# A change to a kernel

A Trainium2 kernel in raw Bass for eight cores. Each change is traced through the code before it is run; then its result is given, and at the end why.

## The inputs

From the reference program:

~~~python
D_MODEL = 1024
BATCH = 16
SEQ = 256
DEPTH = 2
DEC_BATCH = 8
DEC_SEQ = 1024
PAST_LEN = 512
GRID_W = 64
N_EVEN = (DEPTH + 1) // 2
N_ODD = DEPTH // 2
D_MIX = D_MODEL
D_FF = 4 * D_MODEL
EPS = 1e-6
GLA_HEADS = 4
GLA_DK_HEAD = (D_MODEL // 2) // GLA_HEADS
GLA_DV_HEAD = (3 * D_MODEL // 4) // GLA_HEADS
GLA_DK = GLA_HEADS * GLA_DK_HEAD
GLA_DV = GLA_HEADS * GLA_DV_HEAD
GLA_LOWRANK = 16
GLA_TAU = 16.0
GLA_CHUNK = 64
FNET_WIDTH = D_MIX - GLA_DV
FNET_GROUPS = 4
FNET_GROUP_DIM = FNET_WIDTH // FNET_GROUPS
EV_SIZES = (GLA_DK, GLA_DK, GLA_DV, GLA_DV, GLA_LOWRANK, GLA_LOWRANK, FNET_WIDTH)
EV_IN = sum(EV_SIZES)
GMLP_WIDTH = D_MIX // 2
GMLP_GROUPS = 4
GMLP_GROUP_DIM = GMLP_WIDTH // GMLP_GROUPS
GMLP_CHUNK = 128
CONV_WIDTH = D_MIX - GMLP_WIDTH
CONV_K = 3
OD_SIZES = (2 * GMLP_WIDTH, CONV_WIDTH, CONV_WIDTH, CONV_WIDTH)
OD_IN = sum(OD_SIZES)
N_MOD = 6
kernel_name = "hybrid_diffusion_gla_fnet_gmlp_shortconv_step"
def setup_inputs(seed: int = 0) -> dict:
    key = jax.random.key(seed)
    ks = iter(jax.random.split(key, 40))
    nrm = lambda shape, s: jax.random.normal(next(ks), shape, jnp.float32) * s
    D = D_MODEL
    st_shape = (DEC_BATCH, N_EVEN, GLA_HEADS, GLA_DK_HEAD, GLA_DV_HEAD)
    return {
        "x_prompt": nrm((BATCH, SEQ, D), 1.0),
        "x_sample": nrm((DEC_BATCH, DEC_SEQ, D), 1.0),
        "state_gla_fwd": nrm(st_shape, 0.5),
        "state_gla_bwd": nrm(st_shape, 0.5),
        "c": nrm((DEC_BATCH, D), 1.0),
        "c_ctx": nrm((D,), 1.0),
        "ada_w": nrm((DEPTH, D, N_MOD * D), 0.5 * D ** -0.5),
        "ada_b": nrm((DEPTH, N_MOD * D), 0.02),
        "norm_mix_g": 1.0 + nrm((DEPTH, D), 0.02),
        "norm_ffn_g": 1.0 + nrm((DEPTH, D), 0.02),
        "ffn_w1": nrm((DEPTH, D, D_FF), D ** -0.5),
        "ffn_w2": nrm((DEPTH, D_FF, D), D_FF ** -0.5),
        "ev_w_in": nrm((N_EVEN, D, EV_IN), D ** -0.5),
        "ev_w_out": nrm((N_EVEN, D_MIX, D), D_MIX ** -0.5),
        "gla_w2_f": nrm((N_EVEN, GLA_LOWRANK, GLA_DK), GLA_LOWRANK ** -0.5),
        "gla_b2_f": nrm((N_EVEN, GLA_DK), 0.5),
        "gla_w2_b": nrm((N_EVEN, GLA_LOWRANK, GLA_DK), GLA_LOWRANK ** -0.5),
        "gla_b2_b": nrm((N_EVEN, GLA_DK), 0.5),
        "gla_norm_g": 1.0 + nrm((N_EVEN, GLA_DV_HEAD), 0.02),
        "od_w_in": nrm((N_ODD, D, OD_IN), D ** -0.5),
        "od_w_out": nrm((N_ODD, D_MIX, D), D_MIX ** -0.5),
        "gmlp_ws": nrm((N_ODD, GMLP_GROUPS, GMLP_CHUNK, GMLP_CHUNK), GMLP_CHUNK ** -0.5),
        "gmlp_b": 1.0 + nrm((N_ODD, GMLP_GROUPS, GMLP_CHUNK), 0.02),
        "conv_w": nrm((N_ODD, CONV_K, CONV_WIDTH), CONV_K ** -0.5),
        "final_norm_g": 1.0 + nrm((D,), 0.02),
    }
~~~

## The kernel

This version passes the check below. Parts that the changes do not touch are left out, as marked.

~~~python
import contextlib
import numpy as np
import concourse.bass as bass
import concourse.mybir as mybir
from concourse.bass_utils import run_bass_kernel_spmd
F32 = mybir.dt.float32
BF16 = mybir.dt.bfloat16
AF = mybir.ActivationFunctionType
ALU = mybir.AluOpType
NCORES = 8
D = 1024
NSLOT = 3
T_ALL = 1536
NMB = 3
EPS = 1e-6
MO = (2, 0, 1)
XP = (2, 0, 1)
def _consts():
# ... lines 19 to 25 left out
    cb = np.zeros((128, CB_W2), np.float32)
# ... lines 27 to 56 left out
CB_ID, CB_TRI, CB_MASK, CB_CS, CB_W2, CB_WST, CB_N = 0, 128, 384, 640, 896, 1920, 2432
# ... lines 58 to 64 left out
        self.at = {k: (i + 1) * step for i, k in enumerate(order or [])}
    def done(self, key):
        self.count += self.step
        if self.fixed:
            assert self.at[key] == self.count, (key, self.at[key], self.count)
        else:
            assert key not in self.at, key
            self.at[key] = self.count
        return self.sem, self.step
# ... lines 74 to 78 left out
    def wait_ge(self, event, key):
        value = event.at[key]
        if self.passed.get(event, 0) >= value:
            return
        if self.due:
            self.engine.wait_ge(*self.due)
        self.passed[event] = value
        self.due = (event.sem, value)
# ... lines 87 to 95 left out
def build():
# ... lines 97 to 101 left out
    x_d = din("xT", [NMB, 128, 8, 512])
# ... lines 103 to 106 left out
    wst_d = din("wst", [128, 512])
# ... lines 108 to 123 left out
    with contextlib.ExitStack() as es:
        def sb(name, shape, dt=F32):
            return es.enter_context(nc.sbuf_tensor("sb_" + name, list(shape), dt))
        def event(name, order=None, step=1):
            return Event(nc, es, name, order, step)
# ... lines 129 to 132 left out
        B = sb("B", [128, 8256], BF16)
        hT = sb("hT", [128, 8, T_ALL], BF16)
        slots = [sb("slot%d" % i, [128, 8192], BF16) for i in range(NSLOT)]
        cb = sb("cb", [128, CB_N], BF16)
        SR = sb("SR", [128, 2, 2, 192])
        pp = sb("pp", [128, PP_N])
        onesb = sb("onesb", [128, 128], BF16)
        cst = sb("cst", [128, 2])
# ... lines 141 to 144 left out
        lnr = sb("lnr", [128, 512])
# ... lines 146 to 151 left out
        xT = [xall[:, XP[m]] for m in range(NMB)]
# ... lines 153 to 214 left out
        acc = [B[:, (3 + i) * 1024:(4 + i) * 1024].bitcast(F32) for i in range(3)]
# ... lines 216 to 218 left out
        in_slot = [[] for _ in range(NSLOT)]
# ... lines 220 to 247 left out
        for i, key in enumerate(late):
# ... lines 249 to 265 left out
        def step_of(h, d, g, jj):
            s, blk = loc(d, g)
            return h * 6 + SORD.index(s), (jj if d == 0 else 1 - jj), blk
# ... lines 269 to 283 left out
        EVO = [(m, oc) for m in MO for oc in range(8)]
        TR_AFTER = {(2, 7): (0, 1, 2, 3), (0, 2): (4,), (0, 3): (5,), (0, 4): (6,), (0, 5): (7,)}
        JORD = [4 * m + k for m in MO for k in range(4)]
        GM_AFTER = {(2, 1): 7, (2, 3): 8, (2, 5): 9, (2, 7): 10, (0, 1): 11}
        PARTS = (slice(0, 320), slice(320, 512))
# ... lines 289 to 296 stand in the diff
            else:
                SQ1 += [(n, m, b * 4 + o, 0) for b in range(2) for m in MO for o in range(4)]
        SQ1 += [(4, LASTB, 4 + o, 1) for o in range(4)]
        def direct(n, m, c):
            return n == 4 and c >= (4 if m == LASTB else 7)
        ADDS = [u for u in SQ1 if u[2] and not direct(*u[:3])]
        RING = [u for u in SQ1 if not direct(*u[:3])]
        sq_at = {u: i for i, u in enumerate(RING)}
        def last_add(n, m):
            return [u for u in ADDS if u[:2] == (n, m)][-1]
        SHARED = (4, 5, 6)
        FIN = [(m, c, 0) for m in MO for c in range(8)] + [(LASTB, c, 1) for c in range(8)]
        def shared(m, c):
            return m != MO[0] and c in SHARED
        def sq_tile(n, m, c, part):
            if direct(n, m, c):
                return hT[:, c - 4 if m == LASTB else 4 + MO.index(m), 0:512]
            return sqf[sq_at[n, m, c, part] % 3]
        def sum_tile(n, m):
            if (n, m) == (4, LASTB):
                return hT[:, 6, 0:512]
            return sums[(n * 3 + MO.index(m)) % 2]
        d_pp, d_cb, d_cbw, d_wst, d_gbs = (landing("d_" + nm, [nm]) for nm in ("pp", "cb", "cbw", "wst", "gbs"))
        d_x = {m: [landing("d_x%d_%d" % (m, i), ["x"]) for i in range(4 if m == 2 else 2)] for m in range(3)}
        d_x2 = {m: [landing("d_xb%d_%d" % (m, i), [m]) for i in range(2)] for m in range(3)}
        d_w = [landing("d_slot%d" % i, [nm for nm in in_slot[i] if W[nm][2] is not None and nm != "dft"]) for i in range(NSLOT)]
        d_dft = landing("d_dft", ["dft"])
        d_ck = [landing("d_ck%d" % c, ["ada", "rows"]) for c in range(8)]
# ... lines 325 to 331 stand in the diff
        H_ACT = [(n, m, c) for n in range(4) for m in MO for c in range(8) if not (n == 0 and m == 2)]
        a_h = event("a_h", H_ACT)
        a_sg = event("a_sg", [u for m in MO for u in ([("a", j) for j in range(4 * m, 4 * m + 4)] +
                                                      [("b", g) for g in (2 * m, 2 * m + 1)])])
        a_q = event("a_q", [u[1:] for u in FILL if u[0] == "q"])
# ... lines 337 to 348 left out
        v_set = event("v_set", range(5))
# ... lines 350 to 373 left out
        RES += [("f", 1, 1, LASTB, 4 + o, 1) for o in range(4)]
# ... lines 375 to 383 left out
        a_g = event("a_g", [u[1:] for u in SQ1 if u[0] == 4 and shared(*u[1:3])])
        p_sp = event("p_sp", [(G, n, blk) for G in GS for n in range(2) for blk in range(2)
                              if not (n == 0 and SORD[G % 6] >= 4)])
        p_ac = event("p_ac", ADDS)
        p_sx = event("p_sx", [(G, blk) for G in GS if SORD[G % 6] >= 4 for blk in range(2)])
        t_ck = event("t_ck")
        t_st, t_ada, t_lr, t_fin, t_sg, t_xcs, t_q, t_k, t_v, t_a, t_b, t_tr, t_u, t_sc, t_o = (
            event("t_" + nm) for nm in ("st", "ada", "lr", "fin", "sg", "xcs", "q", "k", "v", "a", "b", "tr", "u", "sc", "o"))
        t_og, t_dft, t_out, t_w1, t_w2, t_gbc, t_z, t_gu, t_gv, t_gm = (
            event("t_" + nm) for nm in ("og", "dft", "out", "w1", "w2", "gbc", "z", "gu", "gv", "gm"))
        PE, ACT, DVE, POOL, SP = (Queue(e) for e in (nc.tensor, nc.scalar, nc.vector, nc.gpsimd, nc.sync))
        psum = {}
        slot_end = {}
        class Banks:
# ... lines 398 to 400 left out
            def take(self, key, event_, done_key):
# ... lines 402 to 406 left out
                psum[key] = psf[bank]
                return psum[key]
        emptied = {}
        main, aux = Banks(range(6)), Banks((6, 7))
        def parts_of(l, hf, b, m):
            return 2 if (l, hf, b, m) == (1, 1, 1, LASTB) else 1
# ... lines 413 to 419 left out
        def x_done(m, c):
            return d_x[m][c // (2 if m == 2 else 4)], "x"
        def slot_of(name):
            return slots[W[name][0]]
        def loaded(name):
            return d_w[W[name][0]], name
        def tensor_program():
            mm = nc.tensor.matmul
            def stat0(m, c):
                if c == 0:
                    aux.take(("st", 0, m), a_ln, (0, m, 0))
                PE.wait_ge(a_sq, (0, m, c))
                i = SQ0.index((0, m, c)) % 8
                PE(mm(psum["st", 0, m][:], onesb[:], B[:, i * 512:(i + 1) * 512], start=c == 0, stop=c == 7)).then_inc(*t_st.done((0, m, c)))
            def stat(n, m, part=0):
                ps = aux.take(("st", n, m, part), a_ln, (n, m, part))
                cs = cols(n, m, 7, part)
                PE.wait_ge(p_ac, last_add(n, m))
                i = PE(mm(ps[:, cs], onesb[:], sum_tile(n, m)[:, cs], start=True, stop=n < 4))
                for c in range(8):
                    if direct(n, m, c):
                        PE.wait_ge(a_sq, (n, m, c, part))
                        i = PE(mm(ps[:, cs], onesb[:], sq_tile(n, m, c, part)[:, cs], start=False, stop=c == 7))
                i.then_inc(*t_st.done((n, m, part)))
            def ada(l, b):
# ... lines 445 to 448 left out
                PE.wait_ge(a_sc, 0)
                for oc in range(8):
                    for kc in range(8):
                        i = PE(mm(ps[:, oc * 2:oc * 2 + 2], w[:, kc, oc * 128:(oc + 1) * 128], scT[:, kc * 2:kc * 2 + 2],
# ... lines 453 to 455 left out
            def channels(out, w, col, ncol, n, m):
                for kc in range(8):
                    PE.wait_ge(*h_done(n, m, kc))
                    i = PE(mm(out, w[:, kc, col:col + ncol], hT[:, kc, msl(m)], start=kc == 0, stop=kc == 7))
                return i
            def tokens(out, w, col, ncol, n, j):
                for kc in range(8):
# ... lines 463 to 468 stand in the diff
            wE = slots[2][:, 0:6400].rearrange("p (k n) -> p k n", k=8)
            wC, wG = wE[:, :, 0:288], wE[:, :, 288:800]
            wGb = slots[0][:, 0:2048].rearrange("p (k n) -> p k n", k=8)
            FIRST = [("lr", 2), ("fin", 2, 0), ("fin", 2, 1), ("sg", 8), ("sg", 9), ("sg", 10)]
# ... lines 473 to 475 left out
            for kc in range(8):
                ps = aux.take(("ck", kc), v_pm, kc)
                w = slots[kc // 4][:, kc % 4 * 2048:(kc % 4 + 1) * 2048].rearrange("p (k n) -> p k n", k=8)
                PE.wait_ge(d_ck[kc], "rows")
                PE.wait_ge(a_sc, 0)
                for b in range(2):
                    for k in range(8):
# ... lines 483 to 488 stand in the diff
                    if u[0] == "lr":
                        i = PE(mm(ps[0:32, :], wC[:, kc, 0:32], h, start=kc == 0, stop=kc == 7))
                    elif u[0] == "fin":
                        i = PE(mm(ps[:], wC[:, kc, 32 + u[2] * 128:160 + u[2] * 128], h, start=kc == 0, stop=kc == 7))
                    else:
                        i = PE(mm(ps[:], hT[:, kc, tsl(u[1])], wG[:, kc, :], start=kc == 0, stop=kc == 7))
                    if kc == 7 and u[0] == "lr":
                        i.then_inc(*t_lr.done(2))
                    elif kc == 7 and u[0] == "fin":
# ... lines 498 to 513 stand in the diff
                    channels(ps[0:32, :], wC, 0, 32, 0, m).then_inc(*t_lr.done(m))
                for c2 in range(2):
                    unit += 1
                    next_unit()
                    if m != 2:
# ... lines 519 to 527 left out
                for j in xcs_of(m):
# ... lines 529 to 532 left out
                    PE.wait_ge(d_cb, "cb")
                    for c2 in range(2):
# ... lines 535 to 539 left out
                        i_ = PE(mm(ps[:, c2 * 256:(c2 + 1) * 256], lt, cs64, start=True, stop=True))
# ... lines 541 to 556 left out
            def fill(u):
                kind = u[0]
                if kind == "q":
                    _, h, m = u
                    ps = quick.take(u, a_q, (h, m))
                    channels(ps[:], head_weight(h), 0, 128, 0, m).then_inc(*t_q.done((h, m)))
                elif kind == "k":
                    _, h, m = u
                    ps = quick.take(u, v_k, (h, m))
                    channels(ps[:], head_weight(h), 128, 128, 0, m).then_inc(*t_k.done((h, m)))
                elif kind == "v":
                    _, h, g = u
# ... lines 569 to 575 left out
                elif kind == "gs":
                    _, sq_, c2 = u
                    d256 = slots[2][:, 7168:8192].rearrange("p (j k n) -> p j k n", j=2, k=2)
                    ps = quick.take(u, *((a_gs, sq_) if c2 else (v_gs, sq_)))
                    PE.wait_ge(v_xcs, 11)
                    for jj in range(2):
                        for k in range(2):
                            i = PE(mm(ps[:, 0:256], xcs[:, 8 + 2 * sq_ + jj, c2, k * 128:(k + 1) * 128], d256[:, jj, k, :],
# ... lines 584 to 586 left out
                elif kind == "gl":
                    c2 = u[1]
                    dv = slots[1][:].rearrange("p (k j t) -> p k j t", k=2, j=8)
                    for par in range(2):
# ... lines 591 to 593 left out
                        for jq in range(4):
                            for k in range(2):
                                i = PE(mm(ps[:], xcs[:, par * 4 + jq, c2, k * 128:(k + 1) * 128], dv[:, k, par * 4 + jq, :],
# ... lines 597 to 648 left out
            def scores(h, g):
                ps = quick.take(("sc", h, g), v_msk, (h, g))
                for jj in range(2):
                    for d in range(2):
                        s, blk = loc(d, g)
                        o = jj * 256 + d * 128
                        PE.wait_ge(v_qe, h * 6 + SORD.index(s))
# ... lines 656 to 658 left out
            def outputs(h, g):
                par = h % 2
                at = ats[P2.index((h, g)) % 2]
# ... lines 662 to 722 left out
            def ffn(l):
                n = 1 + 2 * l
                for hf in range(2):
# ... lines 726 to 738 left out
                    for b in range(2):
                        name = ("w2", l, hf, b)
                        w = v3(slot_of(name), 16, 512)
                        for mi, m in enumerate(MO):
                            for part in range(parts_of(l, hf, b, m)):
                                for o in range(4):
# ... lines 745 to 747 left out
                                    cs = cols(n + 1, m, b * 4 + o, part) if hf else slice(0, 512)
                                    ps = main.take(("w2",) + key, v_res, ("f",) + key)
                                    PE.wait_ge(*loaded(name))
                                    for kc in range(16):
                                        PE.wait_ge(v_sqr, (l, hf, kc // 8, m, kc % 8))
                                        i = PE(mm(ps[:, cs], w[:, kc, o * 128:(o + 1) * 128], aT[:, kc, msl(m)][:, cs],
# ... lines 754 to 758 left out
            def ffn_stats(l, p):
                n = 2 + 2 * l
                if p in ((17, 22) if l else (18, 22)):
                    stat(n, MO[(p - 17) // 4])
                if l and p == 26:
                    stat(n, MO[2])
            for e, (m, oc) in enumerate(EVO):
                if e in (12, 20):
                    stat(1, MO[(e - 12) // 8])
# ... lines 768 to 772 left out
            for mi, m in enumerate(MO):
                for oc in range(8):
                    if mi == 0 and oc == 5:
                        stat(2, MO[2])
# ... lines 777 to 792 left out
            def spatial(j):
                ps = main.take(("gm", j), v_ga, j)
                PE.wait_ge(a_v1, j)
                PE.wait_ge(d_wst, "wst")
                for g in range(4):
                    i = PE(mm(ps[:, g * 128:(g + 1) * 128], v1[:, j, g * 128:(g + 1) * 128], wsT(g), start=True, stop=True))
# ... lines 799 to 805 left out
            for e, (m, oc) in enumerate(EVO):
                if e in (12, 20):
                    stat(3, MO[(e - 12) // 8])
# ... lines 809 to 812 left out
            stat(4, MO[2], 1)
        tensor_program()
        def gpsimd_program():
            dma = nc.gpsimd.dma_start
            def load(name):
                slot, n, src = W[name]
                at = in_slot[slot].index(name)
                if at:
                    POOL.wait_ge(*slot_end[in_slot[slot][at - 1]])
                POOL(dma(out=slots[slot][:, 0:n], in_=src)).then_inc(*d_w[slot].done(name))
# ... lines 823 to 830 stand in the diff
                POOL(dma(out=slots[c // 4][:, c % 4 * 2048:(c % 4 + 1) * 2048], in_=adp_d[c])).then_inc(*d_ck[c].done("ada"))
                POOL(dma(out=slots[2][:, c * 800:(c + 1) * 800], in_=evE_d[c])).then_inc(*d_ck[c].done("rows"))
            load("evGb")
# ... lines 834 to 842 stand in the diff
                h, s = head_of(G)
                par = h % 2
                k = 0 if s < 4 else s - 3
                for n in range(2):
                    for blk, (d, g) in enumerate(blocks(s)):
# ... lines 848 to 850 left out
                        if s >= 4:
                            state = SC[:, d, :]
                            POOL.wait_ge(v_st, (G, 0, blk))
                        else:
                            state = SL[d][(2 * s + n) % 3]
                            if s == 0 and n == 0:
                                POOL.wait_ge(d_s0[d], h)
                            else:
                                G1, n1, b1 = step_of(h, d, g if n else (g - 1 if d == 0 else g + 1), 1 - (j % 2))
                                POOL.wait_ge(v_st, (G1, n1, b1))
                        if h >= 2:
                            POOL.wait_ge(t_o, (h - 2, g))
                        if s == 0 and n == 0:
                            POOL(nc.gpsimd.tensor_copy(spv[par][:, d, j, :], state)).then_inc(*p_sp.done((G, n, blk)))
                            continue
                        dec, ready = decay(G, n, blk, d)
                        POOL.wait_ge(a_eb, ready)
                        scaled(spv[par][:, d, j, :], state, dec).then_inc(*p_sp.done((G, n, blk)))
                        if s >= 4:
                            POOL.wait_ge(v_st, (G, 1, blk))
                            col = blk * 256 + (127 + 128 * n if d == 0 else 128 * (1 - n))
                            scaled(St[k][d], St[k][d], eb[G % 3][:, col:col + 1]).then_inc(*p_sx.done((G, blk)))
            for it in range(3, NG + 3):
                carried_states(it - 3)
                if it == 5:
                    load(("ada", 0, 3))
                elif it == 11:
# ... lines 878 to 907 stand in the diff
                nonlocal at
                while names[at] != name:
                    load(names[at])
                    at += 1
                load(name)
                at += 1
            load(names[0])
            load(names[2])
            add_all(1, slice(0, 22))
            load(names[1])
            at = 3
            add_all(1, slice(22, 24))
            loads_to(("w2", 0, 1, 1))
            add_all(2, slice(0, 11))
            loads_to("odH")
            add_all(2, slice(11, 22))
            loads_to("odUV")
            add_all(2, slice(22, 24))
            loads_to(("w1", 1, 0, 1))
            add_all(3, slice(0, 22))
            loads_to(("w2", 1, 0, 0))
            add_all(3, slice(22, 24))
            loads_to(("w2", 1, 1, 1))
            add_all(4, slice(0, 24))
            for m, c, part in FIN:
                if shared(m, c):
                    cs = cols(4, m, 7, part)
                    POOL.wait_ge(a_root, (4, m, part))
                    POOL.wait_ge(a_g, (m, c, part))
                    POOL(nc.gpsimd.tensor_tensor(out=xT[m][:, c, cs], in0=xT[m][:, c, cs], in1=rstd[:, cs],
                                                 op=ALU.mult)).then_inc(*p_y.done((m, c, part)))
        def decay(G, n, blk, d):
            h, s = head_of(G)
            if n == 0:
                G1 = G - 1
                b1 = [i for i, (dd, _) in enumerate(blocks(s - 1)) if dd == d][0]
                jj = 1 if d == 0 else 0
            else:
                G1, b1, jj = G, blk, (0 if d == 0 else 1)
            col = b1 * 256 + jj * 128 + (127 if d == 0 else 0)
            return eb[G1 % 3][:, col:col + 1], G1
# ... lines 949 to 954 stand in the diff
            def reload(m):
                for i in range(2):
                    SP(dma(out=xT[m][:, 4 * i:4 * i + 4, :], in_=x_d[m, :, 4 * i:4 * i + 4, :])).then_inc(*d_x2[m][i].done(m))
            for G in GS:
                h, s = head_of(G)
                if s == 4 and h == 2:
                    SP.wait_ge(*slot_end["evH01"])
                    SP(dma(out=slots[1][:].bitcast(F32), in_=dft_d)).then_inc(*d_dft.done("dft"))
                if s >= 4:
                    for blk, (d, g) in enumerate(blocks(s)):
                        SP.wait_ge(p_sx, (G, blk))
                        SP(dma(out=ns_d[d][s - 4, h], in_=St[s - 3][d])).then_inc(*d_ns[s - 4][d].done(h))
                if s == 3 and h < 3:
                    for blk, (d, g) in enumerate(blocks(s)):
                        SP.wait_ge(v_st, (G, 0, blk))
                        SP.wait_ge(p_sp, (G, 0, blk))
                    for d in range(2):
                        SP(dma(out=SL[d][0], in_=s0_d[d][h + 1])).then_inc(*d_s0[d].done(h + 1))
            SP.wait_ge(t_o, (2, 3))
            SP.wait_ge(p_sp, (17, 1, 1))
            reload(2)
            reload(0)
            SP.wait_ge(t_o, (3, 3))
            SP.wait_ge(p_sp, (23, 1, 1))
            reload(1)
            SP(dma(out=gbt, in_=gbs_d)).then_inc(*d_gbs.done("gbs"))
            def wait_y(m, chunks, part):
                for c in chunks:
                    SP.wait_ge(p_y if shared(m, c) else v_y, (m, c, part))
            for m in MO[:2]:
                for c in range(1, 8, 2):
                    wait_y(m, (c - 1, c), 0)
                    SP(dma(out=y_d[m, :, c - 1:c + 1, :], in_=xT[m][:, c - 1:c + 1, :])).then_inc(*d_y.done((m, c)))
            for part, cs in enumerate(PARTS):
                for c in (3, 7):
                    wait_y(LASTB, range(c - 3, c + 1), part)
                    SP(dma(out=y_d[LASTB, :, c - 3:c + 1, cs], in_=xT[LASTB][:, c - 3:c + 1, cs])).then_inc(*d_y.done((LASTB, c, part)))
            for k in range(2):
                for d in range(2):
                    SP.wait_ge(d_ns[k][d], 3)
            SP.wait_ge(d_y, (MO[2], 7, 1))
            SP.flush()
        def scalar_program():
            def act(out, in_, func, **kw):
                return ACT(nc.scalar.activation(out=out, in_=in_, func=func, **kw))
            def square0(m, c):
                i = SQ0.index((0, m, c))
                if i >= 8:
                    ACT.wait_ge(t_st, SQ0[i - 8])
                i %= 8
                act(B[:, i * 512:(i + 1) * 512], xT[m][:, c, :], AF.Square).then_inc(*a_sq.done((0, m, c)))
            def square(n, m, c, part=0):
                key = (n, m, c, part)
                cs = cols(*key)
                if not direct(n, m, c) and sq_at[key] >= 3:
                    n0, m0, c0, _ = RING[sq_at[key] - 3]
                    ACT.wait_ge(p_ac, (n0, m0, c0 or 1, 0))
                out = sq_tile(*key) if direct(n, m, c) else sq_tile(*key).bitcast(F32)
                act(out[:, cs], xT[m][:, c, cs], AF.Square).then_inc(*a_sq.done(key))
                if n == 4 and shared(m, c):
                    act(xT[m][:, c, cs], xT[m][:, c, cs], AF.Copy, scale=pp[:, PP_GFIN + c:PP_GFIN + c + 1]).then_inc(*a_g.done((m, c, part)))
# ... lines 1016 to 1022 stand in the diff
                    ACT.wait_ge(v_xh, (MO[i - 1], 7))
                elif n == 4 and m != MO[0]:
                    before = MO[MO.index(m) - 1]
                    ACT.wait_ge(v_y, (before, 7, 0))
                    if shared(before, SHARED[-1]):
# ... lines 1028 to 1034 stand in the diff
            def modulate(m, c):
                ACT.wait_ge(v_xh, (m, c))
                ACT.wait_ge(v_pg, c)
                act(hT[:, c, msl(m)], xT[m][:, c, :], AF.Identity, scale=gscT[0][:, 0, c, CI[m]:CI[m] + 1],
                    bias=modT[0][:, c, CI[m]:CI[m] + 1]).then_inc(*a_h.done((0, m, c)))
            def shift(n, m, c):
                l, wh = n // 2, n % 2
                ACT.wait_ge(v_nt, (n, m, c))
                act(hT[:, c, msl(m)], ntm[c % 2][:], AF.Identity,
# ... lines 1044 to 1053 stand in the diff
                square0(0, c)
# ... lines 1055 to 1063 stand in the diff
                        j = 4 * m + unit - 4
                        ACT.wait_ge(t_sg, ("a", j))
                        act(sg[:, j, 0:512], psum["sg", j][:], AF.Silu).then_inc(*a_sg.done(("a", j)))
                    elif unit >= 12:
                        g = 2 * m + unit - 12
                        ACT.wait_ge(t_sg, ("b", g))
                        act(sg[:, 2 * g:2 * g + 2, 512:768], psum["sgb", g][:].rearrange("p (j n) -> p j n", j=2),
# ... lines 1071 to 1077 stand in the diff
                        modulate(MO[i + 1], c)
            def fill(u):
                kind = u[0]
                if kind == "q":
                    _, h, m = u
# ... lines 1083 to 1085 left out
                    act(q_[h % 2][:, msl(m)], psum[u][:], AF.Copy, scale=128.0 ** -0.5).then_inc(*a_q.done((h, m)))
                elif kind == "v":
                    _, h, g = u
                    ACT.wait_ge(t_v, (h, g))
                    ACT(nc.scalar.copy(out=v_[h % 2][:, 2 * g:2 * g + 2, :],
                                       in_=psum[u][:, 0:384].rearrange("p (j n) -> p j n", j=2))).then_inc(*a_v.done((h, g)))
                elif kind == "gs" and u[2]:
                    ACT.wait_ge(t_dft, u)
                    ACT(nc.scalar.copy(out=hT[:, 7, 1024 + 256 * u[1]:1280 + 256 * u[1]],
                                       in_=psum[u][:, 0:256])).then_inc(*a_gs.done(u[1]))
                elif kind == "gl":
                    ACT.wait_ge(t_dft, ("gl", u[1], 0))
                    ACT(nc.scalar.copy(out=dtmp[u[1]], in_=psum["gl", u[1], 0][:])).then_inc(*a_gl.done(u[1]))
                elif kind == "tr":
                    out_transposes(u[1])
            def out_transposes(j):
                if j % 2:
                    ACT.wait_ge(t_og, j)
                    ACT(nc.scalar.copy(out=hT[:, 0:6, tsl(j)], in_=psum["tr", j][:].bitcast(BF16)[:, 0:768].rearrange(
                        "p (c t) -> p c t", c=6))).then_inc(*a_tr.done(j))
            def softplus(G):
                i = G % 2
                ACT.wait_ge(t_a, G)
                act(ntm[i][:], psum["a", G][:], AF.Exp, scale=-1.0).then_inc(*a_ea.done(G))
# ... lines 1110 to 1112 left out
                act(relu_t[i][:], ntm[i][:], AF.Ln, bias=cst[:, 1:2]).then_inc(*a_la.done(G))
            def decays(G):
# ... lines 1115 to 1123 left out
                act(eb[G % 3], psum["b", G][:], AF.Exp, scale=-1.0).then_inc(*a_eb.done(G))
                if G >= 2:
                    ACT.wait_ge(v_ke, G - 2)
                act(enb[G % 2], psum["b", G][:], AF.Exp).then_inc(*a_enb.done(G))
            def output_roots(h, g):
                c0 = h * 12 + 2 * g
                i = P2.index((h, g))
                ACT.wait_ge(t_o, (h, g))
                for jj in range(2):
# ... lines 1133 to 1136 left out
                    act(junk, psum["o", h, g][:, jj * 192:(jj + 1) * 192], AF.Square, scale=192.0 ** -0.5,
                        accum_out=ssq[:, c0 + jj:c0 + jj + 1]).then_inc(*a_ss.done(((h, g), jj)))
                ACT.wait_ge(a_ss, ((h, g), 1))
                act(lns[:, c0:c0 + 2], ssq[:, c0:c0 + 2], AF.Ln, bias=cst[:, 0:1]).then_inc(*a_l2.done((h, g)))
                ACT.wait_ge(a_l2, (h, g))
                act(rs_t[:, c0:c0 + 2], lns[:, c0:c0 + 2], AF.Exp, scale=-0.5).then_inc(*a_rs.done((h, g)))
# ... lines 1143 to 1153 left out
            def after_out(l, e):
                n = 1 + 2 * l
                if e < 24:
                    m, oc = EVO[e]
                    ACT.wait_ge(v_res, ("o", l, m, oc))
                    square(n, m, oc)
# ... lines 1160 to 1164 left out
            def ffn(l):
                n = 2 + 2 * l
                for hf in range(2):
                    for b in range(2):
                        for mi, m in enumerate(MO):
                            for oc in range(8):
                                e = 24 + mi * 8 + oc
                                key = (l, hf, b, m, oc)
                                i = W1G.index(key)
# ... lines 1174 to 1176 left out
                                act(relu_t[i % 2][:], psum[("w1", l, hf, b), m, oc][:], AF.Relu).then_inc(*a_relu.done(key))
# ... lines 1178 to 1181 left out
                    for p, (_, m, c, part) in enumerate([u for u in SQ1 if u[0] == n]):
# ... lines 1183 to 1188 left out
                        square(n, m, c, part)
# ... lines 1190 to 1194 left out
            for mi, m in enumerate(MO):
                for oc in range(8):
# ... lines 1197 to 1203 left out
                    if oc < 4:
                        ACT.wait_ge(t_gbc, (m, oc))
                        ACT(nc.scalar.copy(out=gbT[:, oc, msl(m)], in_=psum["gbc", m, oc][:])).then_inc(*a_gb.done((m, oc)))
            for oc in range(4):
                for m in MO:
                    ACT.wait_ge(t_gu, (oc, m))
                    act(uT[:, oc, msl(m)], psum["gu", oc, m][:], AF.Gelu_apprx_tanh).then_inc(*a_u.done((oc, m)))
            ACT.wait_ge(v_z, (3, MO[2]))
            for j in JORD:
                ACT.wait_ge(t_gv, j)
                act(v1[:, j, :], psum["gv", j][:], AF.Gelu_apprx_tanh).then_inc(*a_v1.done(j))
# ... lines 1215 to 1219 left out
        def vector_program():
# ... lines 1221 to 1226 left out
            def modulation(l, b):
# ... lines 1228 to 1230 left out
                tt(modT[l][:, b * 8:(b + 1) * 8, :], psum["ada", l, b][:, 0:16].rearrange("p (c k) -> p c k", k=2),
                   pp[:, a0:a0 + 8].unsqueeze(2).to_broadcast([128, 8, 2]), ALU.add).then_inc(*v_mod.done((l, b)))
                if b in (1, 4):
# ... lines 1234 to 1236 left out
                    stt(gscT[l][:, wh, :, :], modT[l][:, b * 8:(b + 1) * 8, :], 1.0,
                        pp[:, g0:g0 + 8].unsqueeze(2).to_broadcast([128, 8, 2]), ALU.add, ALU.mult).then_inc(*v_gsc.done((l, wh)))
            def unit_rms(m, c):
                DVE.wait_ge(a_root, (0, m, 0))
                DVE.wait_ge(*x_done(m, c))
                tt(xT[m][:, c, :], xT[m][:, c, :], rstd[:], ALU.mult).then_inc(*v_xh.done((m, c)))
            def scale(n, m, c):
# ... lines 1244 to 1249 left out
                else:
                    n0, m0, _ = NORMS[NORMS.index((n, m, 0)) - 1]
# ... lines 1252 to 1254 left out
                stt(ntm[c % 2][:], xT[m][:, c, :], gscT[l][:, wh, c, CI[m]:CI[m] + 1], rstd[:], ALU.mult,
                    ALU.mult).then_inc(*v_nt.done((n, m, c)))
            def x_final(n, m, c):
                l = (n - 1) // 2
                DVE.wait_ge(v_res, ("o", l, m, c) if n % 2 else ("f", l, 1, m, c))
            DVE(nc.vector.memset(onesb[:], 1.0 / 1024)).then_inc(*v_set.done(0))
            DVE(nc.vector.memset(cst[:, 0:1], EPS)).then_inc(*v_set.done(1))
            DVE(nc.vector.memset(cst[:, 1:2], 1.0)).then_inc(*v_set.done(2))
# ... lines 1263 to 1271 stand in the diff
                tt(sh_sc, psum["ck", c][:, 0:4].rearrange("p (b k) -> p b k", b=2),
                   pp[:, PP_ADAB + c:PP_ADAB + c + 9:8].unsqueeze(2).to_broadcast([128, 2, 2]), ALU.add).then_inc(*v_pm.done(c))
                DVE.wait_ge(v_pm, c)
                DVE(nc.vector.tensor_scalar(out=gscT[0][:, 0, c, :], in0=modT[0][:, 8 + c, :], scalar1=1.0,
                                            scalar2=pp[:, PP_GMIX + c:PP_GMIX + c + 1], op0=ALU.add,
                                            op1=ALU.mult)).then_inc(*v_pg.done(c))
                DVE.wait_ge(v_pg, c)
                DVE(nc.vector.tensor_scalar(out=hT[:, c, msl(2)], in0=xT[2][:, c, :], scalar1=gscT[0][:, 0, c, 0:1],
                                            scalar2=modT[0][:, c, 0:1], op0=ALU.mult,
# ... lines 1281 to 1287 stand in the diff
                        DVE.wait_ge(t_lr, m)
                        copy(lrT[0:32, msl(m)], psum["lr", m][0:32, :]).then_inc(*v_lr.done(m))
                    elif unit < 4:
                        DVE.wait_ge(t_fin, (m, unit - 2))
                        copy(finT[:, unit - 2, msl(m)], psum["fin", m, unit - 2][:]).then_inc(*v_fin.done((m, unit - 2)))
                    elif 8 <= unit < 12:
                        j = xcs_of(m)[unit - 8]
                        DVE.wait_ge(t_xcs, j)
                        copy(xcs[:, j, :, :], psum["xcs", j][:].rearrange("p (c n) -> p c n", c=2)).then_inc(*v_xcs.done(j))
                    for c in XH_AFTER[i].get(unit, ()):
                        unit_rms(MO[i + 1], c)
# ... lines 1299 to 1315 left out
            def key_copy(G):
# ... lines 1317 to 1319 left out
                copy(ktk[G % 2], psum["kt", G][:].bitcast(BF16)[:, 0:512]).then_inc(*v_kt.done(G))
            def state_steps(G):
                h, s = head_of(G)
                k = 0 if s < 4 else s - 3
                for n in range(1 if s == 3 else 2):
                    for blk, (d, g) in enumerate(blocks(s)):
                        u = psum["u", G, blk][:, n * 192:(n + 1) * 192]
# ... lines 1327 to 1337 left out
                        else:
                            p = 2 * s + n
                            src, dst = SL[d][p % 3], SL[d][(p + 1) % 3]
                            if s == 0 and n == 0:
                                DVE.wait_ge(d_s0[d], h)
                                tt(dst, src, u, ALU.add).then_inc(*v_st.done((G, n, blk)))
# ... lines 1344 to 1347 left out
                            if p >= 2:
                                q = p - 2
                                Gq = h * 6 + SORD.index(q // 2)
                                DVE.wait_ge(p_sp, (Gq, q % 2, [i for i, (dd, _) in enumerate(blocks(q // 2)) if dd == d][0]))
                        dec, ready = decay(G, n, blk, d)
                        DVE.wait_ge(a_eb, ready)
                        stt(dst, src, dec, u, ALU.mult, ALU.add).then_inc(*v_st.done((G, n, blk)))
            def mask(h, g):
                i = P2.index((h, g))
                a4 = att[i % 2][:].rearrange("p (j d t) -> p j d t", j=2, d=2)
                DVE.wait_ge(t_sc, (h, g))
                tt(att[i % 2][:].rearrange("p (j n) -> p j n", j=2), psum["sc", h, g][:].rearrange("p (j n) -> p j n", j=2),
# ... lines 1360 to 1363 left out
                tt(ats[i % 2][:].rearrange("p (j t) -> p j t", j=2), a4[:, :, 0, :], a4[:, :, 1, :],
                   ALU.add).then_inc(*v_att.done((h, g)))
            def gated(h, g):
                c0 = h * 12 + 2 * g
                DVE.wait_ge(a_rs, (h, g))
                for jj in range(2):
                    o = sg[:, 2 * g + jj, h * 192:(h + 1) * 192]
                    stt(o, psum["o", h, g][:, jj * 192:(jj + 1) * 192], rs_t[:, c0 + jj:c0 + jj + 1], o, ALU.mult,
                        ALU.mult).then_inc(*v_og.done(((h, g), jj)))
            def fill(u):
                kind = u[0]
                if kind == "k":
                    _, h, m = u
                    DVE.wait_ge(t_k, (h, m))
                    copy(k_[h % 2][:, msl(m)], psum[u][:]).then_inc(*v_k.done((h, m)))
                elif kind == "gs" and u[2] == 0:
                    DVE.wait_ge(t_dft, u)
                    copy(hT[:, 6, 1024 + 256 * u[1]:1280 + 256 * u[1]], psum[u][:, 0:256]).then_inc(*v_gs.done(u[1]))
                elif kind == "gl":
# ... lines 1383 to 1385 left out
                    for i, op in enumerate((ALU.add, ALU.subtract)):
                        tt(hT[:, 6 + c2, msl(i)], dtmp[c2], psum["gl", c2, 1][:], op).then_inc(*v_gl.done((c2, i)))
# ... lines 1388 to 1421 left out
            def residual(key, l, b, m, oc, ps, cs=slice(0, 512)):
                stt(xT[m][:, oc, cs], ps[:, cs], modT[l][:, b * 8 + oc, CI[m]:CI[m] + 1], xT[m][:, oc, cs], ALU.mult,
                    ALU.add).then_inc(*v_res.done(key))
# ... lines 1425 to 1472 left out
            def final(m, c, part=0):
# ... lines 1474 to 1476 left out
                cs = cols(4, m, 7, part)
# ... lines 1478 to 1486 left out
            for mi, m in enumerate(MO):
                for oc in range(8):
# ... lines 1489 to 1493 left out
                    if oc >= 4:
                        DVE.wait_ge(t_gbc, (m, oc))
                        copy(gcT[:, oc - 4, msl(m)], psum["gbc", m, oc][:]).then_inc(*v_gc.done((m, oc - 4)))
            def cw(oc, k):
                return pp[:, PP_CONV + oc * 3 + k:PP_CONV + oc * 3 + k + 1]
            for oc in range(4):
                z, ac = zs[oc % 2], accs[oc % 2]
                for m in MO:
                    DVE.wait_ge(t_z, (oc, m))
                    DVE.wait_ge(v_gc, (m, oc))
                    tt(z[:, msl(m)], psum["z", oc, m][:], gcT[:, oc, msl(m)], ALU.mult).then_inc(*v_z.done((oc, m)))
# ... lines 1505 to 1507 left out
                for a, b, rw in ((0, 1024, 64), (1024, 1536, 256)):
# ... lines 1509 to 1511 left out
                    stt(a3[:, :, 1:rw], z3[:, :, 0:rw - 1], cw(oc, 0), a3[:, :, 1:rw], ALU.mult, ALU.add).then_inc(*v_cv.done((oc, i + 1)))
                    DVE.wait_ge(v_cv, (oc, i + 1))
                    stt(a3[:, :, 0:rw - 1], z3[:, :, 1:rw], cw(oc, 2), a3[:, :, 0:rw - 1], ALU.mult, ALU.add).then_inc(*v_cv.done((oc, i + 2)))
# ... lines 1515 to 1518 left out
            def spatial(j):
# ... lines 1520 to 1522 left out
                tt(t[:], psum["gm", j][:], gbt, ALU.add).then_inc(*v_ga.done(j))
# ... lines 1524 to 1551 left out
def make_in_maps(inputs, consts):
# ... lines 1553 to 1569 left out
    wst = np.ascontiguousarray(f(inputs["gmlp_ws"])[0].transpose(2, 0, 1).reshape(128, 512))
# ... lines 1571 to 1616 left out
~~~

## The check

Each version is built for the chip and then run in the instruction-level simulator with its race detector on. The run must end, and the outputs must be finite and agree with the reference within bounds. A version can fail by a data race, a semaphore race, a deadlock, NaN or inf, wrong values, a read of memory that it has not written, or a refusal by the build. The simulator fills memory that was never written with NaN and refuses most reads of bytes that still belong to an earlier tile.

## Change 1, to the kernel above

~~~diff
--- before.py
+++ after.py
@@ -289,8 +289,8 @@
         LASTB = MO[2]
         def cols(n, m, c, part):
             return PARTS[part] if (n, m) == (4, LASTB) and c >= 4 else slice(0, 512)
-        SQ0 = [(0, m, c) for m in MO for c in range(8)]
-        SQ1 = []
+        SQ0 = [(0, m, c) for m in MO[:2] for c in range(8)]
+        SQ1 = [(0, LASTB, c, 0) for c in range(8)]
         for n in range(1, 5):
             if n % 2:
                 SQ1 += [(n, m, c, 0) for m, c in EVO]
@@ -325,7 +325,7 @@
         d_s0 = [landing("d_s0_%d" % d, range(4)) for d in range(2)]
         d_ns = [[landing("d_ns%d_%d" % (k, d), range(4)) for d in range(2)] for k in range(2)]
         d_y = landing("d_y")
-        a_sc = event("a_sc", [0])
+        a_sc, a_table = event("a_sc", [0]), event("a_table", [0])
         a_sq = event("a_sq", SQ0 + SQ1)
         NORMS = [(n, m, 0) for n in range(5) for m in MO] + [(4, LASTB, 1)]
         a_ln, a_root = event("a_ln", NORMS), event("a_root", NORMS)
@@ -463,6 +463,10 @@
                     PE.wait_ge(*h_done(n, j // 4, kc))
                     i = PE(mm(out, hT[:, kc, tsl(j)], w[:, kc, col:col + ncol], start=kc == 0, stop=kc == 7))
                 return i
+            def idle_matmuls(ps, n):
+                PE.wait_ge(d_cb, "cb")
+                for _ in range(n):
+                    PE(mm(ps[:], onesb[:], cb[:, 0:512], start=True, stop=True))
             PE.wait_ge(v_set, 4)
             for c in range(8):
                 stat0(2, c)
@@ -483,6 +487,8 @@
                         i = PE(mm(ps[:, b * 2:b * 2 + 2], w[:, k, b * 128:(b + 1) * 128], scT[:, k * 2:k * 2 + 2],
                                   start=k == 0, stop=k == 7))
                 i.then_inc(*t_ck.done(kc))
+                if kc not in (0, 4):
+                    idle_matmuls(psum["ck", kc - 1], 5)
                 PE.wait_ge(v_h, (0, 2, kc))
                 for u in FIRST:
                     ps, h = psum[u], hT[:, kc, msl(2)]
@@ -498,16 +504,16 @@
                         i.then_inc(*t_fin.done(u[1:]))
                     elif kc == 7:
                         i.then_inc(*t_sg.done(("a", u[1])))
-                if kc == 4:
+                if kc == 3:
                     for c in range(8):
                         stat0(0, c)
             slot_end["adaP0"], slot_end["adaP1"] = (t_ck, 3), (t_ck, 7)
-            ST_BEFORE = ({}, {6: (0, 1), 7: (2, 3), 8: (4, 5), 9: (6, 7)}, {})
+            ST_BEFORE = ({}, {8: (0,)}, {})
             for i, m in enumerate(MO):
                 unit = 0
                 def next_unit():
                     for c in ST_BEFORE[i].get(unit, ()):
-                        stat0(MO[i + 1], c)
+                        stat(0, MO[i + 1])
                 unit = 1
                 if m != 2:
                     ps = main.take(("lr", m), v_lr, m)
@@ -823,8 +829,7 @@
             def load_x(m):
                 for i in range(2):
                     POOL(dma(out=xT[m][:, 4 * i:4 * i + 4, :], in_=x_d[m, :, 4 * i:4 * i + 4, :])).then_inc(*d_x[m][i].done("x"))
-            for i in range(4):
-                POOL(dma(out=xT[2][:, 2 * i:2 * i + 2, :], in_=x_d[2, :, 2 * i:2 * i + 2, :])).then_inc(*d_x[2][i].done("x"))
+            POOL.wait_ge(*x_done(2, 5))
             for c in range(8):
                 if c == 4:
                     load_x(0)
@@ -834,9 +839,34 @@
             load_x(1)
             load("evH01")
             POOL(dma(out=cb[0:64, CB_W2:CB_WST], in_=cbw_d)).then_inc(*d_cbw.done("cbw"))
+            def added(n, m, c, part):
+                key = (n, m, c, part)
+                cs = cols(*key)
+                a = acc[MO.index(m) if n else 0]
+                first = (n, m, 0, 0)
+                if c == 1:
+                    POOL.wait_ge(a_sq, first)
+                    before = sq_tile(*first).bitcast(F32)
+                else:
+                    POOL.wait_ge(p_ac, (n, m, c - 1, 0))
+                    before = a
+                out = a
+                if key == last_add(n, m):
+                    out = sum_tile(n, m)
+                    at = NORMS.index((n, m, 0))
+                    if NORMS[at - 2][0] and (n, m) != (4, LASTB):
+                        POOL.wait_ge(t_st, NORMS[at - 2])
+                POOL.wait_ge(a_sq, key)
+                POOL(nc.gpsimd.tensor_tensor(out=out[:, cs], in0=before[:, cs], in1=sq_tile(*key).bitcast(F32)[:, cs],
+                                             op=ALU.add)).then_inc(*p_ac.done(key))
+            def add_all(n, ps):
+                for u in [u for u in SQ1 if u[0] == n][ps]:
+                    if u in ADDS:
+                        added(*u)
+            POOL(dma(out=cb[:, CB_WST:CB_N], in_=wst_d)).then_inc(*d_wst.done("wst"))
+            add_all(0, slice(0, 8))
             load("evH23")
             load(("ada", 0, 2))
-            POOL(dma(out=cb[:, CB_WST:CB_N], in_=wst_d)).then_inc(*d_wst.done("wst"))
             def scaled(out, state, dec):
                 return POOL(nc.gpsimd.tensor_scalar(out=out, in0=state, scalar1=dec, scalar2=None, op0=ALU.mult))
             def carried_states(G):
@@ -878,30 +908,6 @@
                     load(("ada", 0, 4))
                 elif it == 17:
                     load("evO")
-            def added(n, m, c, part):
-                key = (n, m, c, part)
-                cs = cols(*key)
-                a = acc[MO.index(m)]
-                first = (n, m, 0, 0)
-                if c == 1:
-                    POOL.wait_ge(a_sq, first)
-                    before = sq_tile(*first).bitcast(F32)
-                else:
-                    POOL.wait_ge(p_ac, (n, m, c - 1, 0))
-                    before = a
-                out = a
-                if key == last_add(n, m):
-                    out = sum_tile(n, m)
-                    at = NORMS.index((n, m, 0))
-                    if NORMS[at - 2][0] and (n, m) != (4, LASTB):
-                        POOL.wait_ge(t_st, NORMS[at - 2])
-                POOL.wait_ge(a_sq, key)
-                POOL(nc.gpsimd.tensor_tensor(out=out[:, cs], in0=before[:, cs], in1=sq_tile(*key).bitcast(F32)[:, cs],
-                                             op=ALU.add)).then_inc(*p_ac.done(key))
-            def add_all(n, ps):
-                for u in [u for u in SQ1 if u[0] == n][ps]:
-                    if u in ADDS:
-                        added(*u)
             names = [name for name, n, src in DENSE]
             at = 0
             def loads_to(name):
@@ -949,6 +955,8 @@
         def sync_program():
             dma = nc.sync.dma_start
             SP(dma(out=pp[:], in_=pp_d)).then_inc(*d_pp.done("pp"))
+            for i in range(4):
+                SP(dma(out=xT[2][:, 2 * i:2 * i + 2, :], in_=x_d[2, :, 2 * i:2 * i + 2, :])).then_inc(*d_x[2][i].done("x"))
             SP(dma(out=cb[:, 0:CB_W2].bitcast(F32), in_=cbc_d)).then_inc(*d_cb.done("cb"))
             for d in range(2):
                 SP(dma(out=SL[d][0], in_=s0_d[d][0])).then_inc(*d_s0[d].done(0))
@@ -1016,7 +1024,7 @@
             def root(n, m, part=0):
                 cs = cols(n, m, 7, part)
                 i = NORMS.index((n, m, part))
-                ACT.wait_ge(t_st, (n, m, part if n else 7))
+                ACT.wait_ge(t_st, (n, m, part if n or m == LASTB else 7))
                 if (n, m) == (1, MO[0]):
                     ACT.wait_ge(v_ke, NG - 1)
                 elif i and n == 0:
@@ -1028,7 +1036,7 @@
                         ACT.wait_ge(p_y, (before, SHARED[-1], 0))
                 elif i:
                     ACT.wait_ge(v_nt, (*NORMS[i - 1][:2], 7))
-                ps = psum["st", 0, m] if n == 0 else psum["st", n, m, part]
+                ps = psum["st", 0, m] if n == 0 and m != LASTB else psum["st", n, m, part]
                 act(lnr[:, cs], ps[:, cs], AF.Ln, bias=cst[:, 0:1]).then_inc(*a_ln.done((n, m, part)))
                 ACT.wait_ge(a_ln, (n, m, part))
                 act(rstd[:, cs], lnr[:, cs], AF.Exp, scale=-0.5).then_inc(*a_root.done((n, m, part)))
@@ -1044,10 +1052,13 @@
                     bias=modT[l][:, wh * 24 + c, CI[m]:CI[m] + 1]).then_inc(*a_h.done((n, m, c)))
             ACT.wait_ge(d_pp, "pp")
             act(scT[:], pp[:, PP_COND:PP_COND + 16], AF.Silu).then_inc(*a_sc.done(0))
+            ACT.wait_ge(v_set, 2)
+            act(lnr[:, 0:1], cst[:, 1:2], AF.Ln).then_inc(*a_table.done(0))
             for c in range(8):
                 ACT.wait_ge(*x_done(2, c))
                 square0(2, c)
             ACT.wait_ge(v_set, 4)
+            ACT.wait_ge(a_table, 0)
             root(0, 2)
             for c in range(8):
                 ACT.wait_ge(*x_done(0, c))
@@ -1055,9 +1066,9 @@
             root(0, 0)
             for c in range(8):
                 modulate(0, c)
-            AFTER = ({}, {4: (0, 1), 5: (2, 3), 6: (4, 5), 7: (6, 7)}, {})
-            ROOT_AFTER = (None, 8, None)
-            MOD_AFTER = ({}, {9: (0, 1), 10: (2, 3), 11: (4, 5, 6, 7)}, {})
+            AFTER = ({}, {1: (0, 1), 2: (2, 3), 3: (4, 5), 4: (6, 7)}, {})
+            ROOT_AFTER = (None, 7, None)
+            MOD_AFTER = ({}, {7: range(8)}, {})
             for i, m in enumerate(MO):
                 for unit in range(1, 14):
                     if 4 <= unit < 8:
@@ -1071,7 +1082,9 @@
                             AF.Silu).then_inc(*a_sg.done(("b", g)))
                     for c in AFTER[i].get(unit, ()):
                         ACT.wait_ge(*x_done(MO[i + 1], c))
-                        square0(MO[i + 1], c)
+                        if c == 0:
+                            ACT.wait_ge(t_st, SQ0[-1])
+                        square(0, MO[i + 1], c)
                     if unit == ROOT_AFTER[i]:
                         root(0, MO[i + 1])
                     for c in MOD_AFTER[i].get(unit, ()):
@@ -1263,9 +1276,10 @@
             DVE(nc.vector.memset(lrT[32:64, :], 0.0)).then_inc(*v_set.done(3))
             DVE.wait_ge(v_set, 3)
             DVE(nc.vector.memset(lrT[32:33, :], 1.0)).then_inc(*v_set.done(4))
+            unit_rms(2, 0)
             for c in range(8):
-                unit_rms(2, c)
-            for c in range(8):
+                for c0 in ((1,), (2,), (3, 4), (5, 6), (7,), (), (), ())[c]:
+                    unit_rms(2, c0)
                 sh_sc = modT[0][:, c:c + 9:8, :]
                 DVE.wait_ge(t_ck, c)
                 DVE.wait_ge(d_pp, "pp")
@@ -1281,7 +1295,7 @@
                                             op1=ALU.add)).then_inc(*v_h.done((0, 2, c)))
                 for c0 in {5: range(4), 6: range(4, 8)}.get(c, ()):
                     unit_rms(0, c0)
-            XH_AFTER = ({}, {9: (0, 1), 10: (2, 3), 11: (4, 5, 6, 7)}, {})
+            XH_AFTER = ({}, {7: (0, 1, 2), 8: (3,), 9: (4,), 10: (5,), 11: (6, 7)}, {})
             for i, m in enumerate(MO):
                 for unit in range(1, 14):
                     if unit == 1:
~~~

### Trace

1. The hunks, in order.
 - `SQ0` shrinks to 16 keys (blocks 2 and 0). `SQ1` gains `(0, 1, c, 0)` in front.
 - New event `a_table`.
 - New `idle_matmuls` helper, called in the `kc` loop on the bank of `ck, kc-1`.
 - `stat0(0, c)` moves from `kc == 4` to `kc == 3`. `ST_BEFORE` now runs one `stat(0, 1)` before unit 8 of i=1.
 - The `xT[2]` loads move from POOL to SP, and POOL waits on `x_done(2, 5)`.
 - `added`/`add_all` move up, `add_all(0)` is new, and the `wst` load comes earlier.
 - `root` takes new keys for block 1.
 - ACT gains a Ln warm-up on `lnr[:, 0:1]` and new `AFTER`, `ROOT_AFTER`, `MOD_AFTER` tables.
 - DVE interleaves `unit_rms(2, c)` with the `ck` work and gets a new `XH_AFTER`.

2. Fixed event orders. `a_sq` is `SQ0 + SQ1`; ACT does blocks 2 and 0 by `square0`, then `(0,1,0..7,0)`, then n=1, which matches. `p_ac` follows `ADDS`, so `(0,1,1..7,0)` come first, and `add_all(0, slice(0, 8))` skips c=0 and emits these seven before any other add. `t_st` is unordered; its new key `(0,1,0)` cannot collide with `stat0` keys, which now carry m=2 or 0 only. `root` waits `(0,1,0)` and reads `psum["st", 0, 1, 0]`, the key that `stat` takes.

3. Square ring for block 1. `sq_at` is c, tile c % 3. c=3 waits for `RING[0]`, hence `p_ac (0,1,1,0)`, the add that reads tiles 0 and 1. c=4 waits the same add, c=5 waits add 2, c=7 waits add 4. The first n=1 square has index 8, tile 2, and waits `p_ac (0,1,5,0)`, the last reader of tile 2. This ring holds.

4. Can these tiles or `acc[0]` be overwritten while `stat0` still reads them? `acc[0]` is `B[:, 3072:4096]`, the same bytes as square0 slots 6 and 7. At c=0 `ACT.wait_ge(t_st, SQ0[-1])` is `(0,0,7)`, the last `stat0`. POOL first waits `a_sq (0,1,0,0)`, which comes after it. Matmuls complete in program order by the Trainium skill's TensorE page, so that semaphore covers all earlier reads. Closed. The definitions of `sqf` and `sums` are left out.

5. `sums` reuse. `sum_tile(0, 1)` is `sums[2 % 2]`, i.e. `sums[0]`. Then `(1, 0)` gives `sums[4 % 2]`, again `sums[0]`. The guard there has at = 4, `NORMS[2]` = `(0,1,0)`, whose first entry 0 is falsy, so no `t_st` wait is emitted. Does POOL overwrite `sums[0]` before `stat(0, 1)` reads it? Between the two, `carried_states` makes POOL wait `t_o, (h - 2, g)` for h ≥ 2, and PE issues those output matmuls after the phase-0 `stat`. PE order plus that wait orders the read before the write. Closed by `POOL.wait_ge(t_o, (h - 2, g))`.

6. Idle matmuls. Taking banks in turn: st(0,2) 6, ck0 7, ck1 6, ck2 7, ck3 6, st(0,0) 7, ck4 6, ck5 7, ck6 6, ck7 7 (`take` itself is partly left out). At kc=1 the target is bank 7 while ck1 sits in 6; at kc=4 ck3 and ck4 would share 6, and that trip is excluded; at kc=7 the target is 6 and ck7 is in 7. Is DVE still reading the `kc-1` bank? In trip kc-1 PE passed `PE.wait_ge(v_h, (0, 2, kc-1))`, and DVE signals that after `DVE.wait_ge(v_pm, c)`, the read of that bank. No collision. The operands are `onesb` (after `v_set` 4) and `cb[:, 0:512]`, inside the 896 columns that `d_cb` lands.

7. Earlier `stat0(0, c)`. ck5 now takes st(0,0)'s bank and waits `a_ln (0,0,0)`. ACT reaches that after `v_xh (2, 7)`. DVE makes `unit_rms(2, 7)` at the head of trip c=4, before `t_ck` 4, needing only `t_ck` 3. PE reaches `t_ck` 3 and 4 without ck5. The squares need `load_x(0)`, issued by POOL at c=4 with no PE wait. No cycle.

8. DVE interleave. Trip c reads `xT[2][:, c]`: rms 0 before the loop, rms 1 in trip 0, rms 2 in trip 1, 3 and 4 in trip 2, 5 and 6 in trip 3, 7 in trip 4. Each is issued ahead of that trip's `v_pm` operation. The skill's VectorE page says DRAIN alone does not protect a read after write. Here the read waits `v_pm` and `v_pg` of later operations on a strict FIFO, with operations intervening, so a stale read is covered.

9. Loop i=1 for deadlock. PE before unit 8 waits `p_ac (0,1,7,0)`. ACT issues squares after units 1 to 4; POOL adds after `load("evH01")`, whose possible slot wait falls on the finished `ck` stage. ACT root after unit 7 waits `t_st (0,1,0)`, issued before unit 8, plus `v_xh (0, 7)`. ACT then waits in `modulate(1, c)` through `v_xh (1, 7)`, made by DVE after unit 11. PE units 8 to 11 need the six main banks of units 2 to 5, which DVE and ACT emptied by unit 7, and DVE copies xcs itself. Units 12 and 13 reuse the banks of units 6 and 7, also empty. It advances.

10. Loads delayed on POOL: `evH23` and `ada 0 2` now follow the adds. The slots they refill include weights still in use through i=2, as far as the printed uses show, so PE in i=1 cannot depend on them; their slot table is left out. `POOL.wait_ge(*x_done(2, 5))` waits on an SP DMA that has nothing in front that blocks, on a semaphore of its own, fixed at 16.

11. Remaining pieces. The warm-up Ln reads `cst[:, 1:2]` after `v_set` 2 and writes a column that `root(0, 2)` overwrites after `a_table`. GpSimd adds touch only SBUF. Later writers of B on ACT and DVE follow `a_root (0,1,0)`, which follows `t_st` and so all the adds. `unit_rms(1, c)` rewrites `xT[1]` only after that root, hence after the squares.

12. Nothing printed fails. The riskiest new accesses are the squares and `acc[0]` over old square slots, closed by `ACT.wait_ge(t_st, SQ0[-1])`, and the idle writes, closed by the `v_h` wait one trip earlier. The residual risk is aliasing of `sums` in the omitted lines. The forecast is a pass.

Verdict before the run: it passes the check (chance of passing: 80 in 100).

### Result

The version passed the check. It also gave the right result on a Trainium2 chip.

## Why change 1 passed

A near version read memory that it had not written, or went out of bounds:

~~~text
RuntimeError: Attempt to read data for sbuf tensor sb_slot2 (id: 12) accessed memory that's uninitialized
~~~

From that version to this one:

~~~diff
--- before.py
+++ after.py
@@ -465,6 +465,7 @@
                 return i
             def idle_matmuls(ps, n):
+                PE.wait_ge(d_cb, "cb")
                 for _ in range(n):
-                    PE(mm(ps[:], onesb[:], slots[2][:, 7168:7680], start=True, stop=True))
+                    PE(mm(ps[:], onesb[:], cb[:, 0:512], start=True, stop=True))
             PE.wait_ge(v_set, 4)
             for c in range(8):
~~~

The place most easily broken is the operand of the new `idle_matmuls`. Its products are thrown away, but the PE still reads 512 columns of a real buffer, so those bytes must have been written and the read must be ordered after the write. Two lines do this: `PE(mm(ps[:], onesb[:], cb[:, 0:512], start=True, stop=True))` reads columns 0 to 511, inside the 896 that `SP(dma(out=cb[:, 0:CB_W2].bitcast(F32), in_=cbc_d))` fills, and `PE.wait_ge(d_cb, "cb")` waits for that DMA.

The near version read `slots[2][:, 7168:7680]` instead. At that stage slot 2 holds only the `evE_d` rows: `slots[2][:, c * 800:(c + 1) * 800]` for eight `c` ends at column 6400. Columns from 7168 are viewed as `d256` only later, for the `gs` fills. The message names `sb_slot2` as uninitialized, which fits this operand; the rule that refuses it is the simulator's.

The output side holds too. The helper writes the bank of `ck, kc-1`, which DVE has read before the `v_h` that PE waited on one trip earlier, and `if kc not in (0, 4)` skips the trip where the two `ck` tiles would share a bank.

The trace in hindsight. The forecast was right. Step 6 decided it: it recounted the banks, found the `v_h` wait that frees the target, and checked that `cb[:, 0:512]` lies within the 896 columns `d_cb` lands. The near version's message bears on exactly that operand. One count is wrong: step 9 speaks of "the six main banks of units 2 to 5", but those four units hold four of the six; its conclusion does not change. Steps 4 and 6 leaned on left-out lines for `sqf`, `sums` and `take`, and step 10 on the slot table. The pass settles the doubt over `sums` aliasing for the simulated schedule; the chip run gave the right result.

To carry over. When dummy matmuls are added only to keep the PE busy, check their operands like any other read: that the exact columns are already written at that point, and that a wait on the writer precedes them.
